# Two layers, gated linear recurrence and attention, each with product-key experts

A Trainium2 kernel in raw Bass, and a series of changes to it. Each change is traced through the code, then its result is given.

The kernel runs four phases, two layers by two tiles of 128 tokens: layer 0 mixes tokens with `hgrn`, layer 1 with `attention`, and each phase then routes every token to experts. PE projects `xT` against weight chunks into two alternating PSUM banks and writes score pairs to `scp` and `tr`; ACT evacuates banks and transposes and computes the table functions; DVE does the norms, gates and masks. The pool queue gathers expert rows by index into `u_ring` and `v_ring`, and DVE and PE consume them, with ACT forming the `diag` weights, in 16 rounds of eight rows a phase. `run` interleaves the rounds of one phase with the mixing and routing of the next at matching `yield` points on each engine. Counting semaphores such as `to_transpose`, `transposed`, `transposes_read`, `pair_full`, `pair_read` and `projected` order the engines.

## The inputs

The reference program's inputs, by name, type and shape:

~~~text
x: float32 [1, 256, 1024]
hgrn_norm: float32 [1, 1024]
hgrn_w_in: float32 [1, 1024, 4096]
hgrn_lb_logits: float32 [2, 1024]
hgrn_out_norm: float32 [1, 128]
hgrn_w_out: float32 [1, 1024, 1024]
kv_norm: float32 [1024]
w_kv: float32 [1024, 1536]
k_norm: float32 [128]
attn_norm: float32 [1, 1024]
w_q: float32 [1, 1024, 1536]
q_norm: float32 [1, 128]
w_o: float32 [1, 512, 1024]
ffn_norm: float32 [2, 1024]
peer_w_q: float32 [2, 1024, 2048]
peer_sub_keys: float32 [2, 2, 128, 128]
peer_u: float32 [2, 16384, 1024]
peer_v: float32 [2, 16384, 1024]
~~~

## The kernel

This version passes the check below. Parts that the changes do not touch are left out, as marked.

~~~python
import concourse.bass as bass
from concourse import mybir
from contextlib import ExitStack
F32 = mybir.dt.float32
U32 = mybir.dt.uint32
U8 = mybir.dt.uint8
ALU = mybir.AluOpType
ACT = mybir.ActivationFunctionType
AX = mybir.AxisListType
P = 128
D = 1024
KT_D = D // P
TILES = 2
EPS = 1e-6
HG_HEADS = D // P
LEVELS = 7
HALF = P // 2
HD = 128
N_GROUPS, KV_PER_GROUP, Q_PER_KV = 3, 2, 2
NQH = N_GROUPS * KV_PER_GROUP * Q_PER_KV
NKH = N_GROUPS * KV_PER_GROUP
NJH = KV_PER_GROUP * Q_PER_KV
HALF_ROT = HD // 8
HEADS = 8
TOPK = 16
PART = 2
PARTS = ((0, 1), (1, 1), (2, 2), (4, 2), (6, 2))
N_KEYS = 128
N_EXPERTS = N_KEYS * N_KEYS
PHASES = 4
RING = 8
GROUPS = TOPK // RING
ROUNDS = HEADS * GROUPS
SLOTS = HEADS * TOPK
WRING = 4
CHUNK = 2048
LAST_ROWS = 5
VECTOR_ROUNDS, VECTOR_ROWS = (*range(12, 16), *range(28, 32), *range(44, 48)), 2
GELU_CUBE = 0.044715
GELU_SCALE = 0.7978845608028654
LOWEST = -3.0e38
EARLY, LATER, LATE = 3, 7, 3
ROW_LINKS = 4
PSUM_ROUNDS = 6
PIECES = (((0, 512, 2, 0), (512, 256, 1, 512), (768, 256, 1, 0)), ((0, 512, 1, 0), (512, 512, 1, 512)))
RSQRT_SEED = float(0x5F3759DF)
W_IN, W_OUT, W_KV, W_Q, W_O, W_P0, W_P1, W_END = 0, 16, 20, 26, 32, 34, 42, 50
LAYER_ROWS = ((*range(W_IN, W_KV), *range(W_P0, W_P1)), (*range(W_KV, W_P0), *range(W_P1, W_END)))
LENT, AHEAD = 7, 3
LENT_FIRST = W_KV
LENT_OF = (RING // 2, LENT - RING // 2)
# ... lines 52 to 68 left out
CHUNKS, HOMES, RINGED, KEPT = place_chunks()
GAIN_ROWS = 5
ROW_HG, ROW_KV, ROW_ATT, ROW_F0, ROW_F1 = range(GAIN_ROWS)
GAIN_HG = GAIN_KV = 0
GAIN_F0 = GAIN_F1 = 1
GAIN_ATT = 2
PLANS = {
# ... lines 76 to 80 left out
class Chain:
    def __init__(self, engine, sem):
        self.engine, self.sem, self.n, self.base, self.step = engine, sem, 0, 0, None
    def tick(self, ins):
        self.n += 1
        ins.then_inc(self.sem, 1)
    def link(self, ins):
        self.tick(ins)
        self.engine.wait_ge(self.sem, self.base + self.n if self.step is None else self.step + (self.base + self.n))
    def enter(self, i, per):
        self.base, self.n, self.per, self.step = self.base + self.n, 0, per, i * per
    def leave(self, count):
        assert self.n == self.per, self.n
        self.base, self.n, self.step = self.base + count * self.per, 0, None
def later_half(a, level):
    return a.rearrange("p (b s w) -> p b s w", s=2, w=P >> level)[:, :, 1, :]
class Count:
# ... lines 98 to 104 left out
    def next(self, name, n=1):
        self.met[name] = self.met.get(name, 0) + n
        return self.met[name]
def build(nc, x_d, wall_d, gains_d, lb_d, headg_d, rope_d, amask_d, lmask_d, ident_d, iota_d, skt_d,
          u_d, v_d, out_d):
    ctx = ExitStack()
    with ctx:
        def sb(name, shape, dt=F32):
            return ctx.enter_context(nc.sbuf_tensor(name, shape, dt))
        def sem(name):
            return ctx.enter_context(nc.semaphore(name))
# ... lines 116 to 139 left out
        def part(first, size):
            return arena[:, first:first + size]
        qT, kT, bT, eT, qe, ke, gi, raw, on, sT, vi, state = (part(n * D, D) for n in range(12))
        keyT = part(0, NKH * TILES * P).rearrange("p (n t) -> p n t", n=NKH)
        val = part(1536, TILES * NKH * HD).rearrange("p (t n) -> p t n", t=TILES)
# ... lines 145 to 154 left out
        ahead = [part(first, CHUNK) for first in (6144, 0, 2048)]
        s_all = part(8192, 2048).rearrange("p (n a k) -> p n a k", n=HEADS, a=2)
        ms = sb("ms", [P, 16])
        rs = sb("rs", [P, 16])
        rt = sb("rt", [P, 16])
        hr = sb("hr", [P, 1])
        xr = sb("xr", [P, TILES])
        den = sb("den", [P, 4])
        nmx = sb("nmx", [P, 4])
        tv = sb("tv", [P, PART, 2, TOPK])
        ti = sb("ti", [P, PART, 2, TOPK], U32)
        tif = sb("tif", [P, PART, 2, TOPK])
        cand = sb("cand", [P, PART, TOPK * TOPK])
# ... lines 168 to 170 left out
        abf = sb("abf", [P, PART, 2, TOPK])
        hot = xn[:, :].rearrange("p (m n) -> p m n", n=TOPK)
        ef = sb("ef", [P, PART, 2, TOPK])
        en = sb("en", [P, PART, TOPK])
# ... lines 175 to 181 left out
        def pb(name, width):
            return ctx.enter_context(nc.psum_tensor(name, [P, width], F32))
# ... lines 184 to 233 left out
        PHASE_OF = [(0, 0), (0, 1), (1, 0), (1, 1)]
        block = ctx.enter_context(nc.Block())
        def by_vector(n):
            return VECTOR_ROWS * sum(m < n for m in VECTOR_ROUNDS)
        def first_for_pe(n):
            return VECTOR_ROWS if n in VECTOR_ROUNDS else 0
        def worked_by_pe(n, r):
            return n * RING + r + 1 - by_vector(n) - first_for_pe(n)
        def rows_for_pe(phase, n):
            return RING - LAST_ROWS if phase == PHASES - 1 and n == ROUNDS - 1 else RING
        def run(rows_of, mixer, route):
            def side(phase):
                yield from mixer(phase)
                yield from route(phase)
            parts = {}
            for parts[0] in side(0):
                pass
            for phase in range(PHASES):
                following = side(phase + 1) if phase + 1 < PHASES else iter(())
                plan = PLANS[phase]
                for done, kinds in enumerate(plan):
                    rows_of(phase, done, done + 1)
                    for kind in kinds:
                        if kind == "R":
                            next(parts[phase])
                        else:
                            parts[phase + 1] = next(following)
                if len(plan) < ROUNDS:
                    rows_of(phase, len(plan), ROUNDS - GROUPS)
                    rows_of(phase, ROUNDS - GROUPS, ROUNDS)
                assert next(following, None) is None and next(parts[phase], None) is None
        @block.sync
        def _(sp):
            def gain(n, row):
                return gains[:, n, :], gains_d[row:row + 1, :].to_broadcast([P, D])
# ... lines 269 to 287 left out
            def stream(first, count):
                for n in range(first, first + count):
                    load(n)
# ... lines 291 to 323 left out
        def _(pool):
            nc.gpsimd.memset(qe, 0.0).then_inc(cleared, 1)
            nc.gpsimd.memset(sT, 0.0).then_inc(cleared, 1)
            pool.sem_inc(u_used, RING)
            pool.sem_inc(v_used, 1 + RING)
            def fetch(ring, table, arrived, n, r):
                slot = n * RING + r
                chunk = r // 2 + (RING // 2 if ring is v_ring else 0)
                if n == 0 and chunk < LENT:
                    pool.wait_ge(lent_free, chunk + 1)
                if ring is u_ring:
                    pool.wait_ge(u_used, slot + 1)
                elif n - 1 in VECTOR_ROUNDS and r < VECTOR_ROWS:
                    pool.wait_ge(row_added, by_vector(n - 1) + r + 1)
                else:
                    pool.wait_ge(v_used, slot + 2 - by_vector(n))
                nc.gpsimd.indirect_dma_start(
                    out=ring[:, r, :], out_offset=None, in_=table,
                    in_offset=bass.IndirectOffsetOnAxis(ap=idx_all[:, slot:slot + 1], axis=0)).then_inc(arrived[r], 16)
            for n in range(PHASES * ROUNDS):
                if n % GROUPS == 0:
                    pool.wait_ge(idx_ready, n // GROUPS + 1)
                for r in range(RING):
                    fetch(u_ring, u_d, u_in, n, r)
                for r in range(RING):
                    fetch(v_ring, v_d, v_in, n, r)
        @block.vector
        def _(dve):
            V = nc.vector
            chain = Chain(dve, dve_side)
            rows = Chain(dve, dve_rows)
            link, tick = chain.link, chain.tick
            count = Count()
            def tt(out, a, b, op):
                return V.tensor_tensor(out, a, b, op)
            def wait_next(sem, n=1):
                dve.wait_ge(sem, count.next(sem.name, n))
            def over(ap, n):
                return ap.unsqueeze(2).to_broadcast([P, ap.shape[1], n])
            def rsqrt(n, count_of):
                y, m, t = rs[:, 0:n], ms[:, 0:n], rt[:, 0:n]
                link(V.tensor_scalar(m, m, 1.0 / count_of, EPS, ALU.mult, ALU.add))
                link(V.tensor_scalar(t.bitcast(U32), m.bitcast(U32), 1, None, ALU.logical_shift_right))
                tick(V.tensor_scalar(y.bitcast(U32), t.bitcast(U32), -1.0, RSQRT_SEED, ALU.mult, ALU.add))
                link(V.tensor_scalar(m, m, -0.5, None, ALU.mult))
                for _ in range(3):
                    if n == 1:
                        link(V.scalar_tensor_tensor(out=t, in0=y, scalar=m, in1=y, op0=ALU.mult, op1=ALU.mult))
                    else:
                        link(tt(t, y, y, ALU.mult))
                        link(tt(t, t, m, ALU.mult))
                    link(V.scalar_tensor_tensor(out=y, in0=t, scalar=1.5, in1=y, op0=ALU.add, op1=ALU.mult))
            def token_rsqrt(t):
                link(V.scalar_tensor_tensor(out=xn[:, :], in0=h[:, t, :], scalar=1.0, in1=h[:, t, :],
                                            op0=ALU.mult, op1=ALU.mult, accum_out=ms[:, 0:1]))
                rsqrt(1, D)
            def head_rsqrt(src, n):
                link(V.tensor_reduce(ms[:, 0:n], src.rearrange("p (n e) -> p n e", n=n), AX.X, ALU.add))
                rsqrt(n, HD)
            def scale_gain(t, gain, dst, scale):
                link(V.scalar_tensor_tensor(out=dst, in0=h[:, t, :], scalar=scale, in1=gains[:, gain, :],
                                            op0=ALU.mult, op1=ALU.mult))
                count.transposes += 1
                count.normed = count.transposes
                dve.sem_inc(to_transpose, 1)
            def ask():
                dve.sem_inc(argument, 1)
            def answer():
                wait_next(value)
            def from_pe():
                wait_next(pair_full)
            def pair_is_read():
                dve.sem_inc(pair_read, 1)
            def gate_by(x, th):
                link(V.scalar_tensor_tensor(out=x, in0=th, scalar=1.0, in1=x, op0=ALU.add, op1=ALU.mult))
            def heads_of(a, n=HG_HEADS):
                return a.rearrange("p (n e) -> p n e", n=n)
            def lower_bound():
                link(tt(lb_a[:, :], lbl[:, 0, :], lbl[:, 1, :], ALU.max))
                link(tt(lbl[:, :, :], lbl[:, :, :], lb_a[:, :].unsqueeze(1).to_broadcast([P, 2, HG_HEADS]), ALU.subtract))
                ask()
                answer()
                link(tt(lb_a[:, :], lbl[:, 0, :], lbl[:, 1, :], ALU.add))
                link(V.reciprocal(lb_a[:, :], lb_a[:, :]))
                link(tt(lb_b[:, :], lbl[:, 0, :], lb_a[:, :], ALU.mult))
                link(V.tensor_scalar(lb_a[:, :], lb_b[:, :], 0.5, 0.5, ALU.mult, ALU.add))
                link(V.tensor_scalar(lb_b[:, :], lb_b[:, :], -0.5, 0.5, ALU.mult, ALU.add))
            def hgrn(t):
                token_rsqrt(t)
                if t == 0:
                    dve.wait_ge(consts_in, 16 * EARLY)
                scale_gain(t, GAIN_HG, xn[:, :], rs[:, 0:1])
                if t == 0:
                    lower_bound()
                yield
                yield
                if t == 0:
                    dve.wait_ge(later_in, 16 * LATER)
                    link(V.tensor_copy(lmask[:, :, :].rearrange("p l t -> p (l t)"), on))
                wait_next(projected)
                for n in range(HG_HEADS):
                    c = slice(n * P, (n + 1) * P)
                    (link if n == HG_HEADS - 1 else tick)(
                        V.tensor_scalar(raw[:, c], raw[:, c], lb_b[:, n:n + 1], lb_a[:, n:n + 1], ALU.mult, ALU.add))
                ask()
                link(V.tensor_scalar(kT, raw, -1.0, 1.0, ALU.mult, ALU.add))
                answer()
                for n in range(HG_HEADS):
                    c = slice(n * P, (n + 1) * P)
                    (link if n == HG_HEADS - 1 else tick)(
                        V.tensor_tensor_scan(bT[:, c], ones[:, :], eT[:, c], 0.0, ALU.mult, ALU.add))
                def exponents(level):
                    w = P >> level
                    b4, e4 = (a.rearrange("p (n s w) -> p n s w", s=2, w=w) for a in (bT, eT))
                    ref = b4[:, :, 0, w - 1:w].to_broadcast([P, D // (2 * w), w])
                    tick(tt(e4[:, :, 1, :], b4[:, :, 1, :], ref, ALU.subtract))
                    link(tt(e4[:, :, 0, :], ref, b4[:, :, 0, :], ALU.subtract))
                    ask()
                def decay(level, s, dst, src):
                    d, a, e = (x.rearrange("p (n s w) -> p n s w", s=2, w=P >> level)[:, :, s, :] for x in (dst, src, eT))
                    return tt(d, a, e, ALU.mult)
                exponents(1)
                if t > 0:
                    link(V.memset(sT, 0.0))
                else:
                    dve.wait_ge(cleared, 2)
                yield
                wait_next(projected)
                gate_by(qT, ke)
                dve.sem_inc(operands, 1)
                for level in range(LEVELS + 1):
                    if level < LEVELS:
                        answer()
                        q_dst, k_dst = level_buffers[(level + 1) % 2]
                        tick(decay(level + 1, 1, q_dst, qT))
                        link(decay(level + 1, 0, k_dst, kT))
                        dve.sem_inc(operands, 1)
                        if level + 2 <= LEVELS:
                            exponents(level + 2)
                    if level % 2 == 0:
                        yield
                    from_pe()
                    pair = (scp, tr)[count.pairs % 2]
                    count.pairs += 1
                    if level:
                        w = P >> level
                        mask = later_half(lmask[:, level, :], level).unsqueeze(1)\
                            .to_broadcast([P, HG_HEADS, HALF // w, w])
                        link(V.copy_predicated(later_half(sT, level).rearrange("p (n b) w -> p n b w", n=HG_HEADS), mask,
                                               pair[:, 0:512].rearrange("p (n b w) -> p n b w", n=HG_HEADS, w=w)))
                    else:
                        link(V.copy_predicated(heads_of(sT), lmask[:, 0:1, :].to_broadcast([P, HG_HEADS, P]),
                                               heads_of(pair[:, :])))
                    pair_is_read()
                if t > 0:
                    ask()
                    answer()
                    link(tt(qe, qT, eT, ALU.mult))
                dve.sem_inc(operands, 1)
                def gates(c):
                    s = slice(c * 512, (c + 1) * 512)
                    gate_by(gi[:, s], on[:, s])
                    g3 = heads_of(gi[:, s], HG_HEADS // 2)
                    link(tt(g3, g3, headg[:, 0:1, :].to_broadcast([P, HG_HEADS // 2, HD]), ALU.mult))
                wait_next(projected, 2)
                gates(0)
                if t == 0:
                    b3 = heads_of(bT)
                    link(tt(heads_of(eT), b3[:, :, P - 1:P].to_broadcast([P, HG_HEADS, P]), b3, ALU.subtract))
                    ask()
                    answer()
                    link(tt(ke, kT, eT, ALU.mult))
                    dve.sem_inc(to_transpose, 1)
                    count.transposes += 1
                yield
                from_pe()
                answer()
                link(V.tensor_reduce(ms[:, 4:8], heads_of(qT[:, 512:D], 4), AX.X, ALU.add))
                answer()
                rsqrt(HG_HEADS, HD)
                for c in range(2):
                    if c == 1:
                        wait_next(projected)
                        gates(1)
                    for n in range(4 * c, 4 * c + 4):
                        s = slice(n * P, (n + 1) * P)
                        (link if n % 4 == 3 else tick)(
                            V.scalar_tensor_tensor(out=on[:, s], in0=scp[:, s], scalar=rs[:, n:n + 1], in1=gi[:, s],
                                                   op0=ALU.mult, op1=ALU.mult))
                    dve.sem_inc(to_transpose, 1)
                    count.transposes += 1
                pair_is_read()
                count.pairs += 1
                if t == 0:
                    dve.sem_inc(arena_free, 1)
# ... lines 519 to 536 left out
            def attention(t):
# ... lines 538 to 547 left out
                yield
                wait_next(projected)
                norm_heads(ks, NKH, 1)
                rotate(ks, NKH, t)
                dve.sem_inc(to_transpose, 1)
                count.transposes += 1
                yield
                wait_next(projected)
                norm_heads(qs, NQH, 2)
                rotate(qs, NQH, t)
# ... lines 558 to 588 left out
            def key_part(p):
                lo, heads = PARTS[p]
                if p < 3:
                    wait_next(projected)
                pairs = [(n, a) for n in range(heads) for a in range(2)]
                sc = lambda m: s_all[:, lo + m[0], m[1], :]
# ... lines 595 to 605 left out
            def pair_part(phase, p):
                layer, t = PHASE_OF[phase]
                lo, heads = PARTS[p]
                dve.wait_ge(transposed, count.normed)
                hot_n = hot[:, 0:2 * heads * TOPK, :]
                each([lambda n: V.max(cs[:, n, 0:8], cand[:, n, :])], range(heads))
# ... lines 612 to 631 left out
                V.tensor_scalar(idx_all[:, phase * SLOTS + lo * TOPK:phase * SLOTS + (lo + heads) * TOPK],
                                en[:, 0:heads, :].rearrange("p n k -> p (n k)"), float(layer * N_EXPERTS), None, ALU.add)\
                    .then_inc(idx_ready, heads)
            def gate_part(phase, p):
                lo, heads = PARTS[p]
# ... lines 637 to 643 left out
            def route(phase):
# ... lines 645 to 663 left out
                yield
                dve.wait_ge(transposed, count.normed)
                for c in range(2):
                    s = slice(c * 512, (c + 1) * 512)
# ... lines 668 to 687 left out
            def mixer(phase):
                layer, t = PHASE_OF[phase]
                return (attention if layer else hgrn)(t)
# ... lines 691 to 693 left out
                def round_of(i, n):
                    at = lambda per, value: value if i is None else i * (GROUPS * per) + value
                    g = (lo + n) % GROUPS
                    c = slice(g * RING, (g + 1) * RING)
                    tokens = scp[:, :] if phase + 1 == PHASES or lo + n < PSUM_ROUNDS else xp[:, t, :]
                    for r in range(RING):
                        dve.wait_ge(u_in[r], at(16, 16 * (first + n + 1)))
                        V.scalar_tensor_tensor(out=u_ring[:, r, :], in0=u_ring[:, r, :], scalar=1.0, in1=tokens,
                                               op0=ALU.mult, op1=ALU.mult,
                                               accum_out=z[:, g * RING + r:g * RING + r + 1]).then_inc(u_used, 1)
                    dve.wait_ge(u_used, at(RING, RING + (first + n + 1) * RING))
                    gate = (first + n) * RING
                    gate = gate_all[:, gate:gate + RING] if i is None else gate_all[:, bass.ds(i * (GROUPS * RING) + gate, RING)]
                    rows.tick(tt(gz[:, c], gate, z[:, c], ALU.mult))
                    rows.link(tt(zi[:, c], z[:, c], z[:, c], ALU.mult))
                    rows.link(V.tensor_scalar(zi[:, c], zi[:, c], GELU_CUBE, 1.0, ALU.mult, ALU.add))
                    rows.link(tt(zi[:, c], zi[:, c], z[:, c], ALU.mult))
                    dve.sem_inc(zi_ready, 1)
                    dve.wait_ge(ez_ready, at(1, first + n + 1))
                    V.scalar_tensor_tensor(out=act_w[:, c], in0=ez[:, c], scalar=1.0, in1=gz[:, c], op0=ALU.add,
                                           op1=ALU.mult).then_inc(act_ready, 1)
                    for r in range(first_for_pe(first + n)):
                        at_row = by_vector(first + n) + r
                        dve.wait_ge(act_ready, first + n + 1)
                        dve.wait_ge(v_in[r], 16 * (first + n + 1))
                        if at_row:
                            dve.wait_ge(row_added, at_row)
                        V.scalar_tensor_tensor(out=h[:, t, :], in0=v_ring[:, r, :], scalar=act_w[:, g * RING + r:g * RING + r + 1],
                                               in1=h[:, t, :], op0=ALU.mult, op1=ALU.add).then_inc(row_added, 1)
# ... lines 723 to 752 left out
        def _(act):
            A = nc.scalar
# ... lines 755 to 757 left out
            def wait_next(sem, n=1):
                act.wait_ge(sem, count.next(sem.name, n))
            def give(out, in_, func, **more):
                wait_next(argument)
                link(A.activation(out, in_, func, **more))
                act.sem_inc(value, 1)
            def take_transposes(*copies):
                count.transposes += 1
                act.wait_ge(transposed, count.transposes)
                for n, (dst, src) in enumerate(copies):
                    (link if n == len(copies) - 1 else tick)(A.activation(dst, src, ACT.Copy))
                act.sem_inc(transposes_read, 1)
            def take_width(dst):
                take_transposes(*((dst[:, 4 * c:4 * c + 4, :].rearrange("p n t -> p (n t)"), tr[:, c * 512:(c + 1) * 512])
                                  for c in range(2)))
            def take_bank(chunks, *moves):
                count.chunks += chunks
                act.wait_ge(w_used, WRING + count.chunks)
                source = bank[count.banks % 2]
                for n, (dst, first, width, func, scale) in enumerate(moves):
                    (link if n == len(moves) - 1 else tick)(
                        A.activation(dst, source[:, first:first + width], func, scale=scale))
                act.sem_inc(bank_read, 1)
                count.banks += 1
            def hgrn(t):
                def take_half(c, *moves):
                    s = slice(c * 512, (c + 1) * 512)
                    take_bank(2, *((dst[:, s], 0, 512, func, scale) for dst, func, scale in moves))
                tanh_of = lambda dst: (dst, ACT.Tanh, 0.5)
                take_width(xT)
                take_half(0, tanh_of(raw))
                yield
                take_half(1, tanh_of(raw))
                act.sem_inc(projected, 1)
                take_half(0, (qT, ACT.Copy, 0.5), tanh_of(ke))
                yield
                give(eT, raw, ACT.Ln)
                give(eT, eT, ACT.Exp)
                take_half(1, (qT, ACT.Copy, 0.5), tanh_of(ke))
                act.sem_inc(projected, 1)
                take_half(0, (vi, ACT.Copy, 1.0))
                yield
                for level in range(2, LEVELS + 1):
                    give(eT, eT, ACT.Exp)
                    if level == 4:
                        take_half(1, (vi, ACT.Copy, 1.0))
                        act.sem_inc(projected, 1)
                    elif level == 6:
                        take_half(0, (gi, ACT.Copy, 0.5), tanh_of(on))
                        act.sem_inc(projected, 1)
                    if level % 2 == 0:
                        yield
                if t == 0:
                    give(eT, eT, ACT.Exp)
                yield
                if t > 0:
                    give(eT, bT, ACT.Exp)
                act.wait_ge(pair_full, count.next(pair_full.name, LEVELS + 2))
                link(A.activation(qT[:, 512:D], scp[:, 512:D], ACT.Square))
                act.sem_inc(value, 1)
                for n in range(4):
                    s = slice(n * P, (n + 1) * P)
                    (link if n == 3 else tick)(A.activation(qT[:, s], scp[:, s], ACT.Square, accum_out=ms[:, n:n + 1]))
                act.sem_inc(value, 1)
                take_half(1, (gi, ACT.Copy, 0.5), tanh_of(on))
                act.sem_inc(projected, 1)
                if t == 0:
                    take_width(qe.rearrange("p (n t) -> p n t", n=HG_HEADS))
                yield
                for c in range(2):
                    take_transposes((xT[:, 4 * c:4 * c + 4, :].rearrange("p n t -> p (n t)"), tr[:, c * 512:(c + 1) * 512]))
                if t == 0:
                    wait_next(state_full)
                    link(A.activation(state, acc[:, :], ACT.Copy))
                    act.sem_inc(state_read, 1)
                count.chunks += 4
                count.banks += 3
                yield
            def attention(t):
                take_width(xT)
                take_bank(2, (ks[:, 0:512], 0, 512, ACT.Copy, 1.0))
                yield
                take_bank(2, (ks[:, 512:768], 0, 256, ACT.Copy, 1.0), (val[:, t, 0:256], 256, 256, ACT.Copy, 1.0))
                take_bank(2, (val[:, t, 256:768], 0, 512, ACT.Copy, 1.0))
                act.sem_inc(projected, 1)
                yield
                take_width(xT)
# ... lines 845 to 880 left out
            def route(phase):
                layer, t = PHASE_OF[phase]
                def queries(c):
                    take_bank(2, (qpT[layer][:, 4 * c:4 * c + 4, :].rearrange("p n t -> p (n t)"), 0, 512, ACT.Copy, 1.0))
                def scores(c):
                    wait_next(scored)
                    act.wait_ge(factor_ready, phase + 1)
                    link(A.activation(s_all[:, 2 * c:2 * c + 2, :, :].rearrange("p n a k -> p (n a k)"),
                                      bank[count.banks % 2][:, :], ACT.Copy, scale=xr[:, t:t + 1]))
                    act.sem_inc(bank_read, 1)
                    count.banks += 1
# ... lines 892 to 917 left out
            def mixer(phase):
                layer, t = PHASE_OF[phase]
                return (attention if layer else hgrn)(t)
            def gather(phase, lo, hi):
                first = phase * ROUNDS + lo
                def round_of(i, n):
                    at = lambda per, value: value if i is None else i * (GROUPS * per) + value
                    g = (lo + n) % GROUPS
                    c = slice(g * RING, (g + 1) * RING)
                    if phase and lo + n == 0:
                        earlier = PHASE_OF[phase - 1][1]
                        act.wait_ge(acc_done, phase)
                        tick(A.activation(h[:, earlier, 0:512], acc[:, 0:512], ACT.Copy))
                        link(A.activation(h[:, earlier, 512:D], acc[:, 512:D], ACT.Copy))
                        act.sem_inc(acc_read, 1)
                    act.wait_ge(zi_ready, at(1, first + n + 1))
                    A.activation(ez[:, c], zi[:, c], ACT.Tanh, scale=GELU_SCALE).then_inc(ez_ready, 1)
                    act.wait_ge(act_ready, at(1, first + n + 1))
                    for r in range(first_for_pe(first + n), rows_for_pe(phase, lo + n)):
                        act.wait_ge(v_used, at(RING, (first + n) * RING + r + 2 - by_vector(first + n)))
                        A.activation(diag[:, r, :], ident[:, :], ACT.Copy,
                                     scale=act_w[:, g * RING + r:g * RING + r + 1]).then_inc(diag_ready, 1)
                if hi - lo > GROUPS:
                    with act.Fori(0, (hi - lo) // GROUPS) as i:
                        for n in range(GROUPS):
                            round_of(i, n)
                else:
                    for n in range(hi - lo):
                        round_of(None, n)
            act.wait_ge(consts_in, 16 * EARLY)
            give(lbl[:, :, :], lbl[:, :, :], ACT.Exp)
            run(gather, mixer, route)
        @block.tensor
        def _(pe):
            M = nc.tensor.matmul
            count = Count()
            def wait_next(sem, n=1):
                pe.wait_ge(sem, count.next(sem.name, n))
            def transpose(blocks):
                if count.transposes:
                    pe.wait_ge(transposes_read, count.transposes)
                if count.pairs:
                    pe.wait_ge(pair_read, count.pairs)
                for n, src in enumerate(blocks):
                    ins = nc.tensor.transpose(tr[:, n * P:(n + 1) * P], src, ident[:, :])
                ins.then_inc(transposed, 1)
                count.transposes += 1
            def transpose_new(blocks):
                wait_next(to_transpose)
                transpose(blocks)
            def transpose_part(blocks, n, at):
                wait_next(to_transpose)
                pe.wait_ge(transposes_read, count.transposes - min(n, 1))
                if n == 0:
                    pe.wait_ge(pair_read, count.pairs)
                for m, src in enumerate(blocks):
                    ins = nc.tensor.transpose(tr[:, at + m * P:at + (m + 1) * P], src, ident[:, :])
                ins.then_inc(transposed, 1)
                count.transposes += 1
            def width(a):
                return [a[:, n * P:(n + 1) * P] for n in range(KT_D)]
            def take_turn():
                if count.banks >= 2:
                    pe.wait_ge(bank_read, count.banks - 1)
                count.banks += 1
                return bank[(count.banks - 1) % 2]
            def next_chunk():
                n = count.chunks
                count.chunks += 1
                kind, at = HOMES[n]
                if kind == "ring":
                    pe.wait_ge(w_in[at % WRING], 16 * (at // WRING + 1))
                    return w_ring[:, at % WRING, :]
                if kind == "lent":
                    pe.wait_ge(lent_in[2 * at // RING], 16 * LENT_OF[2 * at // RING])
                    return lent[at]
                if kind == "ahead":
                    pe.wait_ge(ahead_in, 16 * AHEAD)
                    return ahead[at]
                pe.wait_ge(kept_in, 16 * (at + 1))
                return kept[:, :]
            def project_chunk(out, c):
                w = next_chunk().rearrange("p (k n) -> p k n", k=KT_D)
                for k in range(KT_D):
                    ins = M(out[:, c * 256:(c + 1) * 256], xT[:, k, :], w[:, k, :], start=k == 0, stop=k == KT_D - 1)
                ins.then_inc(w_used, 1)
            def lent_read(chunks):
                pe.wait_ge(w_used, WRING + LENT_FIRST + chunks)
                pe.sem_inc(lent_free, 1)
            def project(turns, across):
                pe.wait_ge(transposes_read, count.transposes)
                for _ in range(turns):
                    out = take_turn()
                    for c in range(2):
                        if LENT_FIRST < count.chunks <= LENT_FIRST + LENT:
                            lent_read(count.chunks - LENT_FIRST)
                        w = next_chunk().rearrange("p (k n) -> p k n", k=KT_D)
                        if across:
                            for b in range(2):
                                for k in range(KT_D):
                                    ins = M(out[:, (2 * c + b) * P:(2 * c + b + 1) * P], w[:, k, b * P:(b + 1) * P],
                                            xT[:, k, :], start=k == 0, stop=k == KT_D - 1)
                        else:
                            for k in range(KT_D):
                                ins = M(out[:, c * 256:(c + 1) * 256], xT[:, k, :], w[:, k, :], start=k == 0,
                                        stop=k == KT_D - 1)
                        ins.then_inc(w_used, 1)
            def hgrn(t):
                def scores(level):
                    wait_next(operands)
                    if count.pairs >= 2:
                        pe.wait_ge(pair_read, count.pairs - 1)
                    pair = (scp, tr)[count.pairs % 2]
                    count.pairs += 1
                    q, k = level_buffers[level % 2] if level else (qT, kT)
                    for n in range(HG_HEADS):
                        s = slice(n * P, (n + 1) * P)
                        if level:
                            ins = M(pair[:, n * HALF:(n + 1) * HALF].rearrange("p (b w) -> p b w", w=P >> level),
                                    k[:, s], later_half(q[:, s], level), start=True, stop=True)
                        else:
                            ins = M(pair[:, s], k[:, s], q[:, s], start=True, stop=True)
                    ins.then_inc(pair_full, 1)
                transpose_new(width(xn))
                project(1, True)
                yield
                project(2, True)
                yield
                project(1, True)
                project(1, False)
                yield
                for level in range(0, LEVELS + 1, 2):
                    scores(level)
                    scores(level + 1)
                    if level < 4:
                        project(1, False)
                    yield
                gate = take_turn()
                project_chunk(gate, 0)
                if t > 0:
                    pe.wait_ge(state_read, 1)
                wait_next(operands)
                pe.wait_ge(pair_read, count.pairs)
                wait_next(projected, 3)
                for n in range(HG_HEADS):
                    s = slice(n * P, (n + 1) * P)
                    ins = M(scp[:, s], sT[:, s], vi[:, s], start=True, stop=t == 0)
                    if t > 0:
                        ins = M(scp[:, s], qe[:, s], state[:, s], start=False, stop=True)
                ins.then_inc(pair_full, 1)
                count.pairs += 1
                count.next(projected.name, 2)
                project_chunk(gate, 1)
                if t == 0:
                    wait_next(to_transpose)
                    pe.wait_ge(transposes_read, count.transposes)
                    pe.wait_ge(pair_read, count.pairs - 1)
                    for n in range(HG_HEADS):
                        ins = nc.tensor.transpose(tr[:, n * P:(n + 1) * P], ke[:, n * P:(n + 1) * P], ident[:, :])
                    ins.then_inc(transposed, 1)
                    count.transposes += 1
                yield
                for c in range(2):
                    transpose_part(width(on)[4 * c:4 * c + 4], c, c * 512)
                    if t == 0 and c == 0:
                        pe.wait_ge(transposes_read, count.transposes - 1)
                        for n in range(HG_HEADS):
                            s = slice(n * P, (n + 1) * P)
                            ins = M(acc[:, s], qe[:, s], vi[:, s], start=True, stop=True)
                        ins.then_inc(state_full, 1)
                out = take_turn()
                w = next_chunk().rearrange("p (k n) -> p k n", k=KT_D)
                for k in range(KT_D):
                    if k % 4 == 0:
                        pe.wait_ge(transposes_read, count.transposes - 1 + k // 4)
                    ins = M(out[:, 0:256], xT[:, k, :], w[:, k, :], start=k == 0, stop=k == KT_D - 1)
                ins.then_inc(w_used, 1)
                project_chunk(out, 1)
                for _ in range(2):
                    project_chunk(take_turn(), 0)
                yield
            def attention(t):
                transpose_new(width(xn))
                project(1, False)
                yield
                project(2, False)
                yield
                transpose_new(width(xn))
                project(1, False)
                yield
# ... lines 1108 to 1115 left out
                def score(j):
                    pe.wait_ge(pair_read, count.pairs)
                    for g in range(N_GROUPS):
                        ins = M(scp[:, g * nk:(g + 1) * nk], qhT[:, g * NJH + j, :],
# ... lines 1120 to 1145 left out
                yield
            def transpose_probs(blocks):
                pe.wait_ge(transposes_read, count.transposes)
                for n, src in enumerate(blocks):
# ... lines 1150 to 1156 left out
            def route(phase):
# ... lines 1158 to 1161 left out
                def queries(c):
                    project(1, True)
                    turn_of[c] = count.banks
                def scores(c):
                    out = take_turn()
                    pe.wait_ge(bank_read, turn_of[c])
                    for b in range(4):
                        ins = M(out[:, b * P:(b + 1) * P], qpT[layer][:, 4 * c + b, :], skt[:, layer, b % 2, :], start=True,
                                stop=True)
                    ins.then_inc(scored, 1)
# ... lines 1172 to 1202 left out
            def mixer(phase):
                layer, t = PHASE_OF[phase]
                return (attention if layer else hgrn)(t)
# ... lines 1206 to 1211 left out
                def round_of(i, n):
                    at = lambda per, value: value if i is None else i * (GROUPS * per) + value
                    count_of = rows_for_pe(phase, lo + n)
                    for r in range(first_for_pe(first + n), count_of):
                        pe.wait_ge(diag_ready, at(RING, worked_by_pe(first + n, r)))
                        pe.wait_ge(v_in[r], at(16, 16 * (first + n + 1)))
                        for s in halves:
                            ins = M(acc[:, s], diag[:, r, :], v_ring[:, r, s], start=h_last and lo + n == 0 and r == 0,
                                    stop=not h_last and hi == ROUNDS and n == hi - lo - 1 and r == count_of - 1)
                        ins.then_inc(v_used, 1)
# ... lines 1222 to 1247 left out
def kernel(**inputs):
# ... lines 1249 to 1253 left out
    def chunks(w, rows):
        k, n = rows // P, CHUNK // (rows // P)
        return w.reshape(k, P, w.shape[1] // n, n).transpose(2, 1, 0, 3).reshape(-1, P, CHUNK)
# ... lines 1257 to 1285 left out
    for name, a in dict(
# ... lines 1287 to 1291 left out
        args.append(nc.dram_tensor(f"in_{name}", a.shape, mb.dt.from_np(a.dtype), kind="ExternalInput").ap())
    args.append(nc.dram_tensor("out_0", (TILES, P, D), mb.dt.float32, kind="ExternalOutput").ap())
# ... lines 1294 to 1297 left out
~~~

## The check

Each version is built for the chip and then run in the instruction-level simulator with its race detector on. The run must end, and the outputs must be finite and agree with the reference within bounds. A version can fail by a data race (a PSUM bank conflict among them), a semaphore race, a deadlock, NaN or inf, wrong values, a read of memory that it has not written, or a refusal by the build. The simulator fills memory that was never written with NaN and refuses most reads of bytes that still belong to an earlier tile.

## Change 1, to the kernel above

~~~diff
--- before.py
+++ after.py
@@ -819,10 +819,10 @@
                     s = slice(n * P, (n + 1) * P)
                     (link if n == 3 else tick)(A.activation(qT[:, s], scp[:, s], ACT.Square, accum_out=ms[:, n:n + 1]))
                 act.sem_inc(value, 1)
+                if t == 0:
+                    take_width(qe.rearrange("p (n t) -> p n t", n=HG_HEADS))
                 take_half(1, (gi, ACT.Copy, 0.5), tanh_of(on))
                 act.sem_inc(projected, 1)
-                if t == 0:
-                    take_width(qe.rearrange("p (n t) -> p n t", n=HG_HEADS))
                 yield
                 for c in range(2):
                     take_transposes((xT[:, 4 * c:4 * c + 4, :].rearrange("p n t -> p (n t)"), tr[:, c * 512:(c + 1) * 512]))
@@ -965,11 +965,11 @@
             def transpose_new(blocks):
                 wait_next(to_transpose)
                 transpose(blocks)
-            def transpose_part(blocks, n, at):
+            def transpose_part(blocks, n, at, pairs=None):
                 wait_next(to_transpose)
                 pe.wait_ge(transposes_read, count.transposes - min(n, 1))
                 if n == 0:
-                    pe.wait_ge(pair_read, count.pairs)
+                    pe.wait_ge(pair_read, count.pairs if pairs is None else pairs)
                 for m, src in enumerate(blocks):
                     ins = nc.tensor.transpose(tr[:, at + m * P:at + (m + 1) * P], src, ident[:, :])
                 ins.then_inc(transposed, 1)
@@ -1067,7 +1067,6 @@
                 ins.then_inc(pair_full, 1)
                 count.pairs += 1
                 count.next(projected.name, 2)
-                project_chunk(gate, 1)
                 if t == 0:
                     wait_next(to_transpose)
                     pe.wait_ge(transposes_read, count.transposes)
@@ -1076,15 +1075,16 @@
                         ins = nc.tensor.transpose(tr[:, n * P:(n + 1) * P], ke[:, n * P:(n + 1) * P], ident[:, :])
                     ins.then_inc(transposed, 1)
                     count.transposes += 1
-                yield
+                project_chunk(gate, 1)
+                yield
+                if t == 0:
+                    pe.wait_ge(transposes_read, count.transposes)
+                    for n in range(HG_HEADS):
+                        s = slice(n * P, (n + 1) * P)
+                        ins = M(acc[:, s], qe[:, s], vi[:, s], start=True, stop=True)
+                    ins.then_inc(state_full, 1)
                 for c in range(2):
-                    transpose_part(width(on)[4 * c:4 * c + 4], c, c * 512)
-                    if t == 0 and c == 0:
-                        pe.wait_ge(transposes_read, count.transposes - 1)
-                        for n in range(HG_HEADS):
-                            s = slice(n * P, (n + 1) * P)
-                            ins = M(acc[:, s], qe[:, s], vi[:, s], start=True, stop=True)
-                        ins.then_inc(state_full, 1)
+                    transpose_part(width(on)[4 * c:4 * c + 4], c, c * 512, count.pairs - 1)
                 out = take_turn()
                 w = next_chunk().rearrange("p (k n) -> p k n", k=KT_D)
                 for k in range(KT_D):
~~~

The change makes ACT fill `qe` before the last half of `gi`/`on`, and has PE transpose `ke` before `project_chunk(gate, 1)`, run the state matmuls ahead of the `on` transposes, and wait for one fewer `pair_read`. Two things are to be checked: whether `tr` has been fully read when `transpose_part` overwrites it under `count.pairs - 1`, and whether ACT's `take_width(qe)` precedes no event it depends on.

At `t == 0` the eight score levels alternate by `(scp, tr)[count.pairs % 2]`, so `tr` takes indices 1, 3, 5 and 7. The output product, index 8, goes to `scp`, and `count.pairs` becomes 9. The new target is 8, which DVE reaches with `pair_is_read()` for index 7. For either `t` the one pair left out is the output product, which `M(scp[:, s], ...)` never puts in `tr`. The transposed `ke` is covered by `transposes_read` at `count.transposes`. Every reader of `tr` has finished.

ACT's `take_width(qe...)` waits for `transposed` 2. PE raises it after `pair_full` 9, `to_transpose` 2 and `pair_read` 8. DVE raises `to_transpose` for `ke` before its last `from_pe()`, needing the `value` from `give(eT, eT, ACT.Exp)`, which ACT has already given. None of these needs the later `take_half`. PE next issues `project_chunk(gate, 1)`, so `take_half` gets its sixteenth chunk and DVE its `projected` for `gates(1)`. The state products wait for `transposes_read` 2 and read a filled `qe`.

Verdict: it passes the check.

Result: the version passed the check.

## Change 2, to the kernel above

~~~diff
--- before.py
+++ after.py
@@ -491,6 +491,9 @@
                     b3 = heads_of(bT)
                     link(tt(heads_of(eT), b3[:, :, P - 1:P].to_broadcast([P, HG_HEADS, P]), b3, ALU.subtract))
                     ask()
+                wait_next(projected)
+                gates(1)
+                if t == 0:
                     answer()
                     link(tt(ke, kT, eT, ALU.mult))
                     dve.sem_inc(to_transpose, 1)
@@ -502,9 +505,6 @@
                 answer()
                 rsqrt(HG_HEADS, HD)
                 for c in range(2):
-                    if c == 1:
-                        wait_next(projected)
-                        gates(1)
                     for n in range(4 * c, 4 * c + 4):
                         s = slice(n * P, (n + 1) * P)
                         (link if n % 4 == 3 else tick)(
@@ -784,7 +784,11 @@
                     s = slice(c * 512, (c + 1) * 512)
                     take_bank(2, *((dst[:, s], 0, 512, func, scale) for dst, func, scale in moves))
                 tanh_of = lambda dst: (dst, ACT.Tanh, 0.5)
-                take_width(xT)
+                if t == 0:
+                    for c in range(2):
+                        take_transposes((xT[:, 4 * c:4 * c + 4, :].rearrange("p n t -> p (n t)"), tr[:, c * 512:(c + 1) * 512]))
+                else:
+                    take_width(xT)
                 take_half(0, tanh_of(raw))
                 yield
                 take_half(1, tanh_of(raw))
~~~

The change moves DVE's `gates(1)` ahead of the `ke` product, and at `t == 0` has ACT copy the transposed `xn` into `xT` through two `take_transposes` calls. Two things are to be checked: whether the `projected` increment awaited before `gates(1)` can arrive without that later `ke` work, and whether the `transposed` and `transposes_read` counts of PE and ACT agree for `xT`.

At `t == 0` DVE calls `ask()` and then waits for `projected`. ACT answers with `give(eT, eT, ACT.Exp)`, waits for `pair_full` 9, and after its squares runs `take_half(1, (gi, ACT.Copy, 0.5), tanh_of(on))` and the increment. PE's output product needs the `operands` increment that DVE makes before `gates(0)`, and `project_chunk(gate, 1)` stands before PE's `wait_next(to_transpose)` for `ke`. Nothing on that path needs the `ke` product, so this place holds.

PE still transposes `xn` with one `transpose_new(width(xn))`: eight blocks, one `transposed` increment, `count.transposes` of 1. ACT's first `take_transposes` waits for 1, copies columns 0 to 511 of `tr` into `xT[:, 0:4, :]`, and raises `transposes_read` to 1. Its second waits for `transposed` 2, which only PE's next transposes, those of `ke`, raise. `project(1, True)` waits for `transposes_read` 1 and proceeds. At `k == 4` it reads `xT[:, 4, :]`, and no instruction has written `xT[:, 4:8, :]`.

Verdict: it reads memory that it has not written, or goes out of bounds.

Result: the version read memory that it had not written, or went out of bounds.

~~~text
RuntimeError: Attempt to read data for sbuf tensor xT (id: 13) accessed memory that's uninitialized
~~~

## Change 3, on top of change 1

~~~diff
--- before.py
+++ after.py
@@ -14,6 +14,7 @@
 EPS = 1e-6
 HG_HEADS = D // P
 LEVELS = 7
+ORDER = (0, LEVELS, *range(1, LEVELS))
 HALF = P // 2
 HD = 128
 N_GROUPS, KV_PER_GROUP, Q_PER_KV = 3, 2, 2
@@ -158,6 +159,7 @@
         rs = sb("rs", [P, 16])
         rt = sb("rt", [P, 16])
         hr = sb("hr", [P, 1])
+        warm = sb("warm", [P, 1])
         xr = sb("xr", [P, TILES])
         den = sb("den", [P, 4])
         nmx = sb("nmx", [P, 4])
@@ -412,9 +414,16 @@
                 token_rsqrt(t)
                 if t == 0:
                     dve.wait_ge(consts_in, 16 * EARLY)
-                scale_gain(t, GAIN_HG, xn[:, :], rs[:, 0:1])
-                if t == 0:
+                    for c in range(2):
+                        s = slice(c * 512, (c + 1) * 512)
+                        link(V.scalar_tensor_tensor(out=xn[:, s], in0=h[:, t, s], scalar=rs[:, 0:1], in1=gains[:, GAIN_HG, s],
+                                                    op0=ALU.mult, op1=ALU.mult))
+                        dve.sem_inc(to_transpose, 1)
+                        count.transposes += 1
+                    count.normed = count.transposes
                     lower_bound()
+                else:
+                    scale_gain(t, GAIN_HG, xn[:, :], rs[:, 0:1])
                 yield
                 yield
                 if t == 0:
@@ -451,16 +460,19 @@
                 wait_next(projected)
                 gate_by(qT, ke)
                 dve.sem_inc(operands, 1)
-                for level in range(LEVELS + 1):
-                    if level < LEVELS:
-                        answer()
-                        q_dst, k_dst = level_buffers[(level + 1) % 2]
-                        tick(decay(level + 1, 1, q_dst, qT))
-                        link(decay(level + 1, 0, k_dst, kT))
+                for n, level in enumerate(ORDER):
+                    if n < LEVELS:
+                        q_dst, k_dst = level_buffers[(n + 1) % 2]
+                        if n == 0:
+                            link(tt(later_half(q_dst, LEVELS), later_half(qT, LEVELS), later_half(raw, LEVELS), ALU.mult))
+                        else:
+                            answer()
+                            tick(decay(ORDER[n + 1], 1, q_dst, qT))
+                            link(decay(ORDER[n + 1], 0, k_dst, kT))
                         dve.sem_inc(operands, 1)
-                        if level + 2 <= LEVELS:
-                            exponents(level + 2)
-                    if level % 2 == 0:
+                        if 0 < n < LEVELS - 1:
+                            exponents(ORDER[n + 2])
+                    if n % 2 == 0:
                         yield
                     from_pe()
                     pair = (scp, tr)[count.pairs % 2]
@@ -821,8 +833,6 @@
                 act.sem_inc(value, 1)
                 if t == 0:
                     take_width(qe.rearrange("p (n t) -> p n t", n=HG_HEADS))
-                take_half(1, (gi, ACT.Copy, 0.5), tanh_of(on))
-                act.sem_inc(projected, 1)
                 yield
                 for c in range(2):
                     take_transposes((xT[:, 4 * c:4 * c + 4, :].rearrange("p n t -> p (n t)"), tr[:, c * 512:(c + 1) * 512]))
@@ -944,6 +954,8 @@
                 else:
                     for n in range(hi - lo):
                         round_of(None, n)
+            act.wait_ge(cleared, 1)
+            link(A.activation(warm[:, :], qe[:, 0:1], ACT.Exp))
             act.wait_ge(consts_in, 16 * EARLY)
             give(lbl[:, :, :], lbl[:, :, :], ACT.Exp)
             run(gather, mixer, route)
@@ -1004,8 +1016,8 @@
             def lent_read(chunks):
                 pe.wait_ge(w_used, WRING + LENT_FIRST + chunks)
                 pe.sem_inc(lent_free, 1)
-            def project(turns, across):
-                pe.wait_ge(transposes_read, count.transposes)
+            def project(turns, across, by_half=False):
+                pe.wait_ge(transposes_read, count.transposes - (1 if by_half else 0))
                 for _ in range(turns):
                     out = take_turn()
                     for c in range(2):
@@ -1015,6 +1027,8 @@
                         if across:
                             for b in range(2):
                                 for k in range(KT_D):
+                                    if by_half and k == KT_D // 2:
+                                        pe.wait_ge(transposes_read, count.transposes)
                                     ins = M(out[:, (2 * c + b) * P:(2 * c + b + 1) * P], w[:, k, b * P:(b + 1) * P],
                                             xT[:, k, :], start=k == 0, stop=k == KT_D - 1)
                         else:
@@ -1023,7 +1037,8 @@
                                         stop=k == KT_D - 1)
                         ins.then_inc(w_used, 1)
             def hgrn(t):
-                def scores(level):
+                def scores(n):
+                    level = ORDER[n]
                     wait_next(operands)
                     if count.pairs >= 2:
                         pe.wait_ge(pair_read, count.pairs - 1)
@@ -1046,14 +1061,27 @@
                 project(1, True)
                 project(1, False)
                 yield
-                for level in range(0, LEVELS + 1, 2):
-                    scores(level)
-                    scores(level + 1)
-                    if level < 4:
-                        project(1, False)
-                    yield
+                scores(0)
+                scores(1)
+                value = take_turn()
+                project_chunk(value, 0)
+                yield
+                scores(2)
+                project_chunk(value, 1)
+                scores(3)
                 gate = take_turn()
                 project_chunk(gate, 0)
+                yield
+                scores(4)
+                project_chunk(gate, 1)
+                scores(5)
+                gate = take_turn()
+                project_chunk(gate, 0)
+                yield
+                scores(6)
+                scores(7)
+                yield
+                project_chunk(gate, 1)
                 if t > 0:
                     pe.wait_ge(state_read, 1)
                 wait_next(operands)
@@ -1075,7 +1103,6 @@
                         ins = nc.tensor.transpose(tr[:, n * P:(n + 1) * P], ke[:, n * P:(n + 1) * P], ident[:, :])
                     ins.then_inc(transposed, 1)
                     count.transposes += 1
-                project_chunk(gate, 1)
                 yield
                 if t == 0:
                     pe.wait_ge(transposes_read, count.transposes)
~~~

The change visits score levels in `ORDER`, forms level 7 from `raw`, splits the first `xn` into halves, adds a `warm` activation and regroups PE's projections. Two things are to be checked: whether `scores(n)` reads the `level_buffers` entry DVE filled for that step, and whether PE's `transpose_new(width(xn))` starts only after both `to_transpose` increments for `xn`.

`ORDER` is (0, 7, 1, 2, 3, 4, 5, 6). DVE at step `n` fills `level_buffers[(n + 1) % 2]`, so step 2, level 1, is filled in entry 0. PE keeps `level_buffers[level % 2] if level else (qT, kT)` and reads entry 1 for it. At step 1 it takes `k` from entry 1, where DVE wrote only `q_dst`. ACT has also lost the fifth `projected` that `gates(1)` awaits. These are faults, but both engines reach them after their `xn` lines, which open `hgrn(0)`.

There DVE writes `xn[:, 0:512]`, raises `to_transpose` to 1, then writes the other 512 columns and raises it to 2. PE calls `transpose_new(width(xn))`, whose `wait_next(to_transpose)` asks for 1, and transposes all eight blocks. Blocks 4 to 7 lie in the second half. No semaphore puts those reads after DVE's second write, or that write after the reads. PE can transpose the squares that `token_rsqrt` left in `xn`: a data race.

Verdict: it fails with a data race.

Result: the version failed with a data race.

~~~text
RaceCondition: Single-core race (core 0)
WRITE(xn) without proper synchronization with prior op READ(xn) which is PE instruction #5, but this WRITE is only synchronized with PE instructions through #0.
Prior Instruction I-10116 :  PE Matmult out=[dt.float32@tr_set+512:[[1024, 128], [1, 128]]] in=[dt.float32@ident_set:[[128, 128], [1, 128]], dt.float32@xn_set+512:[[1024, 128], [1, 128]]] start_tensor_calc=True stop_tensor_calc=True is_transpose=True tile_size=(128, 128) tile_position=(0, 0) 
[cut]
~~~

## Change 4, on top of change 1

~~~diff
--- before.py
+++ after.py
@@ -819,10 +819,10 @@
                     s = slice(n * P, (n + 1) * P)
                     (link if n == 3 else tick)(A.activation(qT[:, s], scp[:, s], ACT.Square, accum_out=ms[:, n:n + 1]))
                 act.sem_inc(value, 1)
+                take_half(1, (gi, ACT.Copy, 0.5), tanh_of(on))
+                act.sem_inc(projected, 1)
                 if t == 0:
                     take_width(qe.rearrange("p (n t) -> p n t", n=HG_HEADS))
-                take_half(1, (gi, ACT.Copy, 0.5), tanh_of(on))
-                act.sem_inc(projected, 1)
                 yield
                 for c in range(2):
                     take_transposes((xT[:, 4 * c:4 * c + 4, :].rearrange("p n t -> p (n t)"), tr[:, c * 512:(c + 1) * 512]))
@@ -969,7 +969,7 @@
                 wait_next(to_transpose)
                 pe.wait_ge(transposes_read, count.transposes - min(n, 1))
                 if n == 0:
-                    pe.wait_ge(pair_read, count.pairs if pairs is None else pairs)
+                    pe.wait_ge(pair_read, count.pairs)
                 for m, src in enumerate(blocks):
                     ins = nc.tensor.transpose(tr[:, at + m * P:at + (m + 1) * P], src, ident[:, :])
                 ins.then_inc(transposed, 1)
~~~

The change puts ACT's copy of the last half of `gi`/`on` back before `take_width(qe)`, and makes `transpose_part` wait for `count.pairs` whatever `pairs` it is given. Two things are to be checked: whether DVE can reach its last `pair_is_read()` without the `on` transposes that now wait for it, and whether `project_chunk(gate, 1)` can finish before ACT has filled `qe`.

At `t == 0` `count.pairs` is 9 after the output product, so the `on` transposes wait for `pair_read` 9. DVE raises it eight times in the level loop and once after both passes over `on`. Before that last call it waits for `pair_full` 9, two `value` increments and the `projected` for `gates(1)`; its `dve.sem_inc(to_transpose, 1)` does not block, and no line there waits for `transposed`. ACT raises that `projected` after `take_half`, which needs the sixteenth chunk, and PE issues that chunk ahead of the `on` transposes. DVE therefore reaches its ninth `pair_is_read()`.

`project_chunk(gate, 1)` follows the `ke` transposes, which need `to_transpose` 2, `transposes_read` 1 and `pair_read` 8; none comes from filling `qe`. Its own wait is for weights in `next_chunk()`, and it reads `xT` and those weights. ACT's `take_half` can thus run first, then `take_width(qe...)` takes `transposed` 2 and raises `transposes_read` to 2. The state products wait for that 2, so they read a filled `qe`.

Verdict: it passes the check.

Result: the version passed the check.
